# A change to a kernel

A Trainium2 kernel in Tile. Each change is traced through the code before it is run; then its result is given, and at the end why.

## The reference

~~~python
import jax, jax.numpy as jnp
from jax import lax
import numpy as np
D_MODEL = 2048
BATCH = 1
SEQ = 512
DEPTH = 2
DEC_BATCH = 8
DEC_SEQ = 16
PAST_LEN = 256
CHUNK = 64
N_A = DEPTH // 2
N_B = DEPTH - N_A
EXPAND_A = 2
E_A = EXPAND_A * D_MODEL
POOL_WINDOWS = (2, 4, 8, 16)
N_POOL_GROUPS = len(POOL_WINDOWS)
G_A = E_A // N_POOL_GROUPS
POOL_PAD = max(POOL_WINDOWS) - 1
N_HEADS = 16
HEAD_DIM = D_MODEL // N_HEADS
W_B = N_HEADS * HEAD_DIM
Q_BLOCK = 128
EPS = 1e-6
F_BIAS_MEAN = 3.0
kernel_name = 'yoco_pool_fox_streaming_step'
def rmsnorm(x, g):
    xf = x.astype(jnp.float32)
    r = lax.rsqrt(jnp.mean(xf * xf, axis=-1, keepdims=True) + EPS)
    return (xf * r).astype(x.dtype) * g
def pool_mix(u, prev, pos0, w_grp, scale):
    B, T, _ = u.shape
    full = jnp.concatenate([prev.astype(u.dtype), u], axis=1)
    cs = jnp.cumsum(full.astype(jnp.float32), axis=1)
    cs = jnp.pad(cs, ((0, 0), (1, 0), (0, 0)))
    end = cs[:, POOL_PAD + 1:]
    uf = u.astype(jnp.float32)
    pos = pos0 + jnp.arange(T)
    outs = []
    for g, w in enumerate(POOL_WINDOWS):
        sl = slice(g * G_A, (g + 1) * G_A)
        start = lax.slice_in_dim(cs, POOL_PAD + 1 - w, POOL_PAD + 1 - w + T, axis=1)[..., sl]
        cnt = jnp.minimum(pos + 1, w).astype(jnp.float32)
        d = (end[..., sl] - start) / cnt[None, :, None] - uf[..., sl]
        outs.append(jnp.einsum('btc,cd->btd', d, w_grp[g].astype(jnp.float32)))
    y = jnp.concatenate(outs, axis=-1) * scale.astype(jnp.float32)
    return y.astype(u.dtype), full[:, -POOL_PAD:]
def fox_attention(q, k, v, Fq, Fk, q_pos, k_pos):
    B, T, H, Dh = q.shape
    scale = HEAD_DIM ** -0.5
    Fk_t = jnp.transpose(Fk, (0, 2, 1))
    def block(args):
        qb, Fqb, pb = args
        s = jnp.einsum('bqhd,bkhd->bhqk', qb, k, preferred_element_type=jnp.float32) * scale
        s = s + jnp.transpose(Fqb, (0, 2, 1))[..., None] - Fk_t[:, :, None, :]
        mask = k_pos[None, :] <= pb[:, None]
        s = jnp.where(mask[None, None], s, -jnp.inf)
        p = jax.nn.softmax(s, axis=-1)
        o = jnp.einsum('bhqk,bkhd->bqhd', p.astype(v.dtype), v, preferred_element_type=jnp.float32)
        return o.astype(q.dtype)
    if T > Q_BLOCK and T % Q_BLOCK == 0:
        nb = T // Q_BLOCK
        qb = jnp.moveaxis(q.reshape(B, nb, Q_BLOCK, H, Dh), 1, 0)
        Fqb = jnp.moveaxis(Fq.reshape(B, nb, Q_BLOCK, H), 1, 0)
        pb = q_pos.reshape(nb, Q_BLOCK)
        o = lax.map(block, (qb, Fqb, pb))
        return jnp.moveaxis(o, 0, 1).reshape(B, T, H, Dh)
    return block((q, Fq, q_pos))
def trunk(x, pos0, pool_prev, past_k, past_v, past_logf, norm_a, w_in_a, w_grp_a, scale_a, w_out_a,
          norm_kv, w_kv, b_f, norm_b, w_in_b, w_out_b, norm_f):
    B, T, _ = x.shape
    new_pool = []
    for l in range(N_A):
        h = rmsnorm(x, norm_a[l])
        z = h @ w_in_a[l]
        u, gate = z[..., :E_A], z[..., E_A:]
        y, st = pool_mix(u, pool_prev[l], pos0, w_grp_a[l], scale_a[l])
        x = x + (y * jax.nn.silu(gate)) @ w_out_a[l]
        new_pool.append(st)
    hk = rmsnorm(x, norm_kv)
    kvf = hk @ w_kv
    k = kvf[..., :W_B].reshape(B, T, N_HEADS, HEAD_DIM)
    v = kvf[..., W_B:2 * W_B].reshape(B, T, N_HEADS, HEAD_DIM)
    logf = jax.nn.log_sigmoid(kvf[..., 2 * W_B:].astype(jnp.float32) + b_f.astype(jnp.float32))
    if past_k is None:
        k_all, v_all, logf_all = k, v, logf
    else:
        k_all = jnp.concatenate([past_k.astype(k.dtype), k], axis=1)
        v_all = jnp.concatenate([past_v.astype(v.dtype), v], axis=1)
        logf_all = jnp.concatenate([past_logf.astype(jnp.float32), logf], axis=1)
    F_all = jnp.cumsum(logf_all, axis=1)
    P = k_all.shape[1] - T
    q_pos = pos0 + jnp.arange(T)
    k_pos = jnp.arange(P + T)
    Fq = F_all[:, P:]
    for l in range(N_B):
        h = rmsnorm(x, norm_b[l])
        z = h @ w_in_b[l]
        q = z[..., :W_B].reshape(B, T, N_HEADS, HEAD_DIM)
        gate = z[..., W_B:]
        o = fox_attention(q, k_all, v_all, Fq, F_all, q_pos, k_pos).reshape(B, T, W_B)
        x = x + (o * jax.nn.silu(gate)) @ w_out_b[l]
    return rmsnorm(x, norm_f), k, v, logf, jnp.stack(new_pool)
def setup_inputs(seed: int = 0) -> dict:
    key = jax.random.key(seed)
    ks = jax.random.split(key, 20)
    f32 = jnp.float32
    nrm = lambda k, s: jax.random.normal(k, s, f32)
    return {
        'x_prompt': nrm(ks[0], (BATCH, SEQ, D_MODEL)),
        'x_sample': nrm(ks[1], (DEC_BATCH, DEC_SEQ, D_MODEL)),
        'cache_k': nrm(ks[2], (DEC_BATCH, PAST_LEN, N_HEADS, HEAD_DIM)),
        'cache_v': nrm(ks[3], (DEC_BATCH, PAST_LEN, N_HEADS, HEAD_DIM)),
        'cache_logf': jax.nn.log_sigmoid(F_BIAS_MEAN + nrm(ks[4], (DEC_BATCH, PAST_LEN, N_HEADS))),
        'state_pool': nrm(ks[5], (N_A, DEC_BATCH, POOL_PAD, E_A)),
        'norm_a': 1.0 + 0.02 * nrm(ks[6], (N_A, D_MODEL)),
        'w_in_a': nrm(ks[7], (N_A, D_MODEL, 2 * E_A)) * D_MODEL ** -0.5,
        'w_grp_a': nrm(ks[8], (N_A, N_POOL_GROUPS, G_A, G_A)) * G_A ** -0.5,
        'scale_a': 1.0 + 0.02 * nrm(ks[9], (N_A, E_A)),
        'w_out_a': nrm(ks[10], (N_A, E_A, D_MODEL)) * E_A ** -0.5,
        'norm_kv': 1.0 + 0.02 * nrm(ks[11], (D_MODEL,)),
        'w_kv': nrm(ks[12], (D_MODEL, 2 * W_B + N_HEADS)) * D_MODEL ** -0.5,
        'b_f': F_BIAS_MEAN + 0.1 * nrm(ks[13], (N_HEADS,)),
        'norm_b': 1.0 + 0.02 * nrm(ks[14], (N_B, D_MODEL)),
        'w_in_b': nrm(ks[15], (N_B, D_MODEL, 2 * W_B)) * D_MODEL ** -0.5,
        'w_out_b': nrm(ks[16], (N_B, W_B, D_MODEL)) * W_B ** -0.5,
        'norm_f': 1.0 + 0.02 * nrm(ks[17], (D_MODEL,)),
    }
def reference(x_prompt, x_sample, cache_k, cache_v, cache_logf, state_pool, norm_a, w_in_a, w_grp_a,
              scale_a, w_out_a, norm_kv, w_kv, b_f, norm_b, w_in_b, w_out_b, norm_f):
    pool_zero = jnp.zeros((N_A, x_prompt.shape[0], POOL_PAD, E_A), x_prompt.dtype)
    y_prompt, k_prompt, v_prompt, logf_prompt, pool_prompt = trunk(
        x_prompt, 0, pool_zero, None, None, None, norm_a, w_in_a, w_grp_a, scale_a, w_out_a,
        norm_kv, w_kv, b_f, norm_b, w_in_b, w_out_b, norm_f)
    y_sample, k_sample, v_sample, logf_sample, pool_sample = trunk(
        x_sample, cache_k.shape[1], state_pool, cache_k, cache_v, cache_logf, norm_a, w_in_a, w_grp_a,
        scale_a, w_out_a, norm_kv, w_kv, b_f, norm_b, w_in_b, w_out_b, norm_f)
    return (y_prompt, y_sample, k_prompt, v_prompt, logf_prompt, pool_prompt,
            k_sample, v_sample, logf_sample, pool_sample)
_drawn_inputs = setup_inputs
def setup_inputs(seed=0):
    import zlib
    import numpy as np
    out = dict(_drawn_inputs(seed))
    spreads = {}
    factors = {'cache_logf': 8.6,
     'norm_a': 2.772,
     'scale_a': 5.918,
     'norm_kv': 2.903,
     'norm_b': 8.0,
     'norm_f': 7.971}
    for name, (base, spread) in spreads.items():
        noise = np.random.default_rng([zlib.crc32(name.encode()), seed]).standard_normal(out[name].shape)
        drawn = base * np.exp(spread * noise) if base else spread * noise
        out[name] = __import__('jax').numpy.asarray(drawn.astype(out[name].dtype))
    for name, factor in factors.items():
        out[name] = (out[name] * factor).astype(out[name].dtype)
    return out
~~~

## The kernel

This version passes the check below. Parts that the changes do not touch are left out, as marked.

~~~python
import numpy as np
from contextlib import ExitStack
import concourse.bass as bass
import concourse.tile as tile
from concourse import mybir
from concourse._compat import with_exitstack
from concourse.masks import make_identity
F32 = mybir.dt.float32
F32R = mybir.dt.float32r
AF = mybir.ActivationFunctionType
ALU = mybir.AluOpType
AX = mybir.AxisListType
PSUM = bass.MemoryType.PSUM
DRAM = bass.MemoryType.DRAM
P = 128
D = 2048
KT = D // P
NP = 512
NB = 8
NI = 16
NS = NB * NI
NT = NP + NS
TT = NT // P
HALF = NT // 2
E_A = 4096
G_A = 1024
PAST = 256
H = 16
# ... lines 29 to 32 left out
UW = PAD + NP + NB * SEG
@with_exitstack
def tile_yoco_step(ctx, tc, i, o):
    nc = tc.nc
    dma = nc.sync.dma_start
    store = nc.sync.dma_start
    const = ctx.enter_context(tc.tile_pool(name="const", bufs=1))
    big = ctx.enter_context(tc.tile_pool(name="big", bufs=1))
    wp = ctx.enter_context(tc.tile_pool(name="wp", bufs=1))
    dram = ctx.enter_context(tc.tile_pool(name="dram", bufs=1, space=DRAM))
    def csel(t, view, pattern, op, fill, base, cm):
        nc.gpsimd.affine_select(out=view, in_=view, pattern=pattern, compare_op=op, fill=fill, base=base,
                                channel_multiplier=cm)
    def newton_rsqrt(pool, v, r, shape, tag):
        a = pool.tile(shape, F32, tag=tag, name=tag)
        nc.scalar.activation(a, v, AF.Sqrt)
        nc.vector.reciprocal(r, a)
        nc.vector.tensor_tensor(a, r, r, op=ALU.mult)
        nc.vector.tensor_tensor(a, a, v, op=ALU.mult)
        nc.vector.tensor_scalar(a, a, -0.5, 1.5, op0=ALU.mult, op1=ALU.add)
        nc.vector.tensor_tensor(r, r, a, op=ALU.mult)
    ident = const.tile([P, P], F32, name="ident")
    make_identity(nc, ident)
    ones = const.tile([P, P], F32, name="ones")
    nc.vector.memset(ones, 1.0)
# ... lines 58 to 65 stand in the diff
        nc.scalar.activation(hi, x, AF.Copy)
        nc.vector.tensor_tensor(lo, x, hi.bitcast(F32), op=ALU.subtract)
    def wchunk(src, nk, nn, scale=None):
        raw = wp.tile([P, nk, nn], F32, tag="raw", name="raw", bufs=4)
        dma(raw, src)
        if scale is not None:
            nc.vector.tensor_tensor(raw, raw, scale.unsqueeze(2).to_broadcast([P, nk, nn]), op=ALU.mult)
        hi = wp.tile([P, nk, nn], F32R, tag="whi", name="whi", bufs=3)
        lo = wp.tile([P, nk, nn], F32R, tag="wlo", name="wlo", bufs=3)
# ... lines 75 to 82 left out
    def tbank():
        return ps.tile([P, 512], F32, tag="t", name="tb", bufs=2)
    def transpose(out, x, n=P):
        nc.tensor.transpose(out, x, ident[:n, :n])
    win = i["w_in_a"][0].rearrange("(kt p) n -> p kt n", p=P)
    wkv = i["w_kv"].rearrange("(kt p) n -> p kt n", p=P)
# ... lines 89 to 91 left out
    xh = big.tile([P, KT, NT], F32R, tag="xh", name="xh")
    xl = big.tile([P, KT, NT], F32R, tag="xl", name="xl")
    acc = big.tile([P, KT, NT], F32, tag="acc", name="acc")
    with tc.tile_pool(name="pa", bufs=1) as pa, tc.tile_pool(name="psa", bufs=1, space=PSUM) as psa:
        count = [0]
        def psmm():
            count[0] += 1
# ... lines 99 to 124 stand in the diff
                transpose(tp[:, j, :], x[:, 4, j * P : (j + 1) * P])
            nc.vector.tensor_copy(acc[:, ks, NP:], tp)
            xg = pa.tile([P, 2, P], F32, tag="tmp", name="xg")
            nc.vector.tensor_tensor(xg, tp, na_c[:, ks].unsqueeze(2).to_broadcast([P, 2, P]), op=ALU.mult)
            split(xh[:, ks, NP:], xl[:, ks, NP:], xg)
            for j in range(2):
                k = 2 * e + j
                tp = tbank()
                for t in range(4):
                    transpose(tp[:, t * P : (t + 1) * P], x[:, t, j * P : (j + 1) * P])
                nc.scalar.activation(xh[:, k, :NP], tp, AF.Copy, scale=na_c[:, k : k + 1])
# ... lines 136 to 146 stand in the diff
            nc.vector.tensor_scalar(v, v, 1.0 / D, EPS, op0=ALU.mult, op1=ALU.add)
            rs = pa.tile([P, TT], F32, tag="s1", name="rs")
            newton_rsqrt(pa, v, rs, [P, TT], "pp")
            for t in range(TT):
                dg = pa.tile([P, P], F32, tag="us", name="dg")
                nc.vector.tensor_scalar_mul(dg, ident, rs[:, t : t + 1])
                pr = tbank()
                nc.tensor.matmul(pr[:, :P], ones, dg, start=True, stop=True)
                nc.vector.tensor_copy(R[:, t * P : (t + 1) * P], pr[:, :P])
        def gemm_pair(src, nkt, xs, hook=None):
            pp = [psmm(), psmm()]
            for c in range(nkt // 2):
                if hook is not None:
                    hook(c)
                wh, wl = wchunk(src[:, 2 * c : 2 * c + 2, :], 2, 2 * P)
                for b in range(2):
                    for k in range(2):
                        kk = 2 * c + k
                        xhi, xlo = xs(kk)
                        mm3(pp[b], wh[:, k, b * P : (b + 1) * P], wl[:, k, b * P : (b + 1) * P], xhi, xlo, kk == 0,
                            kk == nkt - 1)
            return pp
        def xs(k):
            return xh[:, k, :], xl[:, k, :]
        def u_pair(g, p, last, hook=None):
            c0 = g * G_A + p * 2 * P
            w = 2 << g
            pp = gemm_pair(win[:, :, c0 : c0 + 2 * P], KT, xs, hook)
# ... lines 175 to 177 left out
            for b in range(2):
                ub = pa.tile([P, UW], F32, tag="ub", name="ub")
# ... lines 180 to 219 left out
        def gate_pair(g, p):
            c0 = E_A + g * G_A + p * 2 * P
            pp = gemm_pair(win[:, :, c0 : c0 + 2 * P], KT, xs)
            sg = pa.tile([P, 2, NT], F32, tag="sg", name="sg")
# ... lines 224 to 227 left out
        def y_pair(g, p, sg):
            wg = i["w_grp_a"][0, g].rearrange("(kt p) n -> p kt n", p=P)
            pp = gemm_pair(wg[:, :, p * 2 * P : (p + 1) * 2 * P], 8, lambda k: (d8[0][:, k, :], d8[1][:, k, :]))
            mh = pa.tile([P, 2, NT], F32R, tag="mh", name="mh", bufs=2)
            ml = pa.tile([P, 2, NT], F32R, tag="ml", name="ml", bufs=2)
            for b in range(2):
                t = sg[:, b, :]
                e = g * 8 + p * 2 + b
                nc.vector.scalar_tensor_tensor(halves(t), pp[b][:, :, :HALF], sc_c[:, e : e + 1], halves(t), op0=ALU.mult,
                                               op1=ALU.mult)
                split(mh[:, b, :], ml[:, b, :], t)
            return mh, ml
        def out_pairs(g, p, m, after=None):
            k0 = g * 8 + p * 2
            for c in range(8):
                pp = gemm_pair(wout[:, k0 : k0 + 4, c * 2 * P : (c + 1) * 2 * P], 4,
                               lambda k: (m[k // 2][0][:, k % 2, :], m[k // 2][1][:, k % 2, :]))
                for b in range(2):
                    a = halves(acc[:, 2 * c + b, :])
                    nc.vector.tensor_tensor(a, pp[b][:, :, :HALF], a, op=ALU.add)
                    if after is not None:
                        after(2 * c + b)
# ... lines 250 to 259 stand in the diff
        for g in range(4):
            last = pa.tile([P, 8, PAD], F32, tag="pp", name="last")
            for p in range(4):
                u_pair(g, p, last, start if g + p == 0 else None)
                if pend is not None:
                    out_pairs(*pend)
                    pend = None
            m = []
            for p in range(4):
                sg = gate_pair(g, p)
# ... lines 270 to 272 left out
                m.append(y_pair(g, p, sg))
            pend = (g, 2, m)
        xh = big.tile([P, KT, NT], F32R, tag="xh", name="xh2")
        xl = big.tile([P, KT, NT], F32R, tag="xl", name="xl2")
        sq = pa.tile([P, NT], F32, tag="s0", name="sq")
        def after(k):
            split(xh[:, k, :], xl[:, k, :], acc[:, k, :])
            s = pa.tile([P, NT], F32, tag="tmp", name="sqk")
# ... lines 281 to 287 left out
        v = pa.tile([P, NT], F32, tag="ub", name="v2")
        for s in range(2):
            pr = tbank()
# ... lines 291 to 293 left out
    xres = dram.tile([P, TT, D], F32, name="xres")
    with ExitStack() as ctx2:
        pb = ctx2.enter_context(tc.tile_pool(name="pb", bufs=1))
# ... lines 297 to 300 left out
        scC = dram.tile([P, PAST], F32, name="scC")
        scN = dram.tile([H, NS], F32, name="scN")
        work = []
        def tick():
            while work:
                try:
                    next(work[0])
                    return
                except StopIteration:
                    work.pop(0)
        def proj(src, c0, scale, also=None):
            pp = ps.tile([P, 2, 512], F32, tag="mm", name="mmb", bufs=2)
# ... lines 313 to 322 left out
        def natural(t, n, p_out, s_out, h):
# ... lines 324 to 330 left out
            nc.scalar.activation(n[:, 4, :], b[:, :P], AF.Copy)
            store(p_out[0, :, h, :].rearrange("(t p) d -> p t d", p=P), n[:, :4, :])
            store(s_out[:, :, h, :].rearrange("b s d -> (b s) d"), n[:, 4, :])
        def k_block(h):
            pp = proj(wkv, h * P, nkv_c)
            kt = pb.tile([P, NT], F32, tag="kt", name="kt", bufs=2)
            nc.vector.tensor_tensor(halves(kt), pp[:, :, :HALF], halves(R), op=ALU.mult)
            kh = pb.tile([P, NP], F32R, tag="kh", name="kh")
            kl = pb.tile([P, NP], F32R, tag="kl", name="kl")
            split(kh, kl, kt[:, :NP])
            return kt, kh, kl
        def v_block(h, kt):
            kn = pb.tile([P, TT, P], F32, tag="kn", name="kn")
            pp = proj(wkv, D + h * P, nkv_c, natural(kt, kn, o["k_prompt"], o["k_sample"], h))
            vt = pb.tile([P, NT], F32, tag="vt", name="vt")
            nc.vector.tensor_tensor(halves(vt), pp[:, :, :HALF], halves(R), op=ALU.mult)
            return vt
        def v_rows(h, vt, v):
            vn = pb.tile([P, TT, P], F32, tag="vn", name="vn")
            yield from natural(vt, vn, o["v_prompt"], o["v_sample"], h)
            vh = pb.tile([P, 3, P], F32R, tag="vh", name="vh")
# ... lines 352 to 364 stand in the diff
                for n in range(2):
                    nc.tensor.matmul(pl[32 * q : 32 * q + 32, n, :HALF], wr[:, k, :], acc[:, k, n * HALF : (n + 1) * HALF],
                                     start=(k < 4), stop=(k >= 12))
            lt = pi.tile([P, NT], F32, name="lt")
            nc.vector.tensor_tensor(halves(lt), pl[:, :, :HALF], halves(R), op=ALU.mult)
            sel = pi.tile([P, H], F32, name="sel")
# ... lines 371 to 376 stand in the diff
            bf = pi.tile([P, H], F32, name="bf")
            dma(bf, i["b_f"].partition_broadcast(P))
            NZ = TT * H
            z = pi.tile([P, NZ], F32, name="z")
            nc.vector.tensor_tensor(z.rearrange("p (t h) -> p t h", h=H), pz[:, :NZ].rearrange("p (t h) -> p t h", h=H),
                                    bf.unsqueeze(1).to_broadcast([P, TT, H]), op=ALU.add)
            e = pi.tile([P, NZ], F32, name="e")
# ... lines 384 to 386 left out
            dn = pi.tile([P, NZ], F32, name="dn")
            nc.vector.tensor_scalar_add(dn, e, 2.0)
            nc.vector.reciprocal(dn, dn)
            nc.vector.tensor_tensor(e, e, dn, op=ALU.mult)
            q2 = pi.tile([P, NZ], F32, name="q2")
            nc.vector.tensor_tensor(q2, e, e, op=ALU.mult)
            nc.vector.tensor_scalar_mul(dn, q2, 1.0 / 15)
            for c in (13, 11, 9, 7, 5, 3):
                nc.vector.scalar_tensor_tensor(dn, dn, 1.0 / c, q2, op0=ALU.add, op1=ALU.mult)
            nc.vector.scalar_tensor_tensor(dn, dn, 1.0, e, op0=ALU.add, op1=ALU.mult)
            nc.vector.tensor_scalar_min(z, z, 0.0)
            lf = pi.tile([P, TT, H], F32, name="lf")
# ... lines 399 to 421 stand in the diff
            nc.tensor.matmul(pf[:, 64:128], ones, lfp, start=True, stop=True)
            car = pi.tile([P, 4, H], F32, name="car")
            nc.vector.tensor_copy(car, pf[:, 64:128].rearrange("p (t h) -> p t h", h=H))
            nc.vector.tensor_copy(Fq, pf[:, :64].rearrange("p (t h) -> p t h", h=H))
            for t in range(1, 4):
# ... lines 427 to 462 stand in the diff
                                 stop=True)
            transpose(pq[:H, 2 * P : 3 * P], fn)
            nc.vector.tensor_copy(FqS, pq[:, : 2 * H].rearrange("p (g h) -> p g h", h=H))
# ... lines 466 to 479 stand in the diff
        csel(cm, cm, [[-1, P]], ALU.is_ge, NEG, 0, 1)
        sm = pk.tile([P, 2, NB, NI], F32, name="sm")
        nc.gpsimd.memset(sm, 0.0)
        for g in range(2):
            csel(sm, sm[:, g], [[-32, NB], [-1, NI]], ALU.is_ge, NEG, 128 * g, 1)
            csel(sm, sm[:, g], [[32, NB], [0, NI]], ALU.is_ge, NEG, 31 - 128 * g, -1)
        smf = sm.rearrange("p g b s -> p g (b s)")
# ... lines 487 to 493 stand in the diff
            pp = proj(winb, h * P, nb_c, also)
            sc = float(P) ** -0.5
            nc.vector.scalar_tensor_tensor(qt[:, :HALF], pp[:, 0, :HALF], sc, R[:, :HALF], op0=ALU.mult, op1=ALU.mult)
            nc.vector.scalar_tensor_tensor(qt[:, HALF:], pp[:, 1, : NP - HALF], sc, R[:, HALF:NP], op0=ALU.mult,
                                           op1=ALU.mult)
            nc.vector.scalar_tensor_tensor(qs[:, :, :NI], pp[:, 1, NP - HALF : HALF].rearrange("p (b s) -> p b s", s=NI), sc,
                                           R[:, NP:].rearrange("p (b s) -> p b s", s=NI), op0=ALU.mult, op1=ALU.mult)
            qh = pk.tile([P, NP], F32R, tag="qh", name="qh")
            ql = pk.tile([P, NP], F32R, tag="ql", name="ql")
            split(qh, ql, qt)
            return qt, qh, ql, qs.rearrange("p b s -> p (b s)")
        def gate_block(h, also=None):
            sg = pb.tile([P, NT], F32, tag="vt", name="sgb")
            pp = proj(winb, D + h * P, nb_c, also)
            nc.vector.tensor_tensor(halves(sg), pp[:, :, :HALF], halves(R), op=ALU.mult)
            nc.scalar.activation(sg, sg, AF.Silu)
            if h == H - 1:
                while work:
                    tick()
            nc.vector.tensor_tensor(og[:, h, :], og[:, h, :], sg, op=ALU.mult)
        def load_keys(h):
            fk = pk.tile([P, NP], F32, tag="fk", name="fk")
            dma(fk, scP[h].partition_broadcast(P))
            fs = pk.tile([P, 2, PAST + NS], F32, tag="fs", name="fs")
            for q in range(4):
                dma(fs[32 * q : 32 * q + 32, :, :PAST],
                    scC.rearrange("(g q h) k -> q h g k", g=2, q=4)[q, h].partition_broadcast(32))
            for g in range(2):
                dma(fs[:, g, PAST:], scN[h].partition_broadcast(P))
            kc = pk.tile([P, 2 * NB, P], F32, tag="kc", name="kc")
            dma(kc, i["cache_k"][:, :, h, :].rearrange("b (k p) d -> p (b k) d", p=P))
            return fk, fs, kc
        def load_values(h):
            vc = pk.tile([P, 2 * NB, P], F32, tag="vc", name="vc")
            dma(vc, i["cache_v"][:, :, h, :].rearrange("b (k p) d -> p (b k) d", p=P))
            return vc
        def attn(h, kt, kh, kl, v, q_, fk, fs, kc, vc):
            def turn_keys(kct, g, b):
                a = tbank()
                for j in range(4):
                    transpose(a[:, j * P : (j + 1) * P], kc[:, 8 * g + 4 * b + j, :])
                dst = kct[:, b * 512 : (b + 1) * 512]
                if b % 2:
                    nc.scalar.activation(dst, a, AF.Copy)
                else:
                    nc.vector.tensor_copy(dst, a)
            def running(kct, g):
                sp = psb.tile([P, 512], F32, tag="s", name="sp", bufs=2)
                for q in range(4):
                    b = 4 * g + q
                    nc.tensor.matmul(sp[32 * q : 32 * q + 32, :PAST], qsf[:, 32 * b : 32 * b + 32],
                                     kct[:, q * PAST : (q + 1) * PAST], start=True, stop=True)
                nc.tensor.matmul(sp[:, PAST : PAST + NS], qsf[:, P * g : P * (g + 1)], kt[:, NP:NT], start=True, stop=True)
                nc.vector.scalar_tensor_tensor(s2[:, g, :], sp[:, : PAST + NS], FqS[:, g, h : h + 1], fs[:, g, :],
                                               op0=ALU.add, op1=ALU.subtract)
            def new(t):
# ... lines 550 to 558 left out
                s = pr[t]
                nc.vector.scalar_tensor_tensor(s, sp[:, :kw], Fq[:, t, h : h + 1], fk[:, :kw], op0=ALU.add,
                                               op1=ALU.subtract)
                nc.vector.tensor_tensor(s[:, ts], s[:, ts], cm, op=ALU.add)
                mx = pk.tile([P, 1], F32, tag="mx", name="mx", bufs=2)
                nc.vector.tensor_reduce(mx, s, axis=AX.X, op=ALU.max, negate=True)
                rw = pk.tile([P, 1], F32, tag="rw", name="rw", bufs=2)
                nc.scalar.activation(s, s, AF.Exp, bias=mx, accum_out=rw)
                nc.vector.reciprocal(rw, rw)
                nc.vector.tensor_scalar_mul(s, s, rw)
            def turn_new(t):
                kw = (t + 1) * P
                ts = slice(t * P, kw)
                a = tbank()
                for j in range(t + 1):
                    transpose(a[:, j * P : (j + 1) * P], pr[t][:, j * P : (j + 1) * P])
                n = min(t + 1, 3)
                av = a[:, : n * P].rearrange("p (j q) -> p j q", q=P)
                nc.scalar.activation(pth[:, :n, ts], av, AF.Copy)
                nc.vector.tensor_tensor(ptl[:, :n, ts], av, pth[:, :n, ts].bitcast(F32), op=ALU.subtract)
                if t == 3:
# ... lines 580 to 593 stand in the diff
            kct = pk.tile([P, NB * P], F32, tag="kct", name="kct")
            turn_keys(kct, 1, 0)
            yield
            turn_keys(kct, 1, 1)
            yield
            new(1)
            yield
            running(kct, 1)
            nc.vector.tensor_tensor(s2[:, :, PAST:], s2[:, :, PAST:], smf, op=ALU.add)
            mx = pk.tile([P, 2], F32, tag="mx2", name="mx2", bufs=2)
            nc.vector.tensor_reduce(mx, s2, axis=AX.X, op=ALU.max, negate=True)
            rw = pk.tile([P, 2], F32, tag="rw2", name="rw2", bufs=2)
            for g in range(2):
                nc.scalar.activation(s2[:, g, :], s2[:, g, :], AF.Exp, bias=mx[:, g : g + 1], accum_out=rw[:, g : g + 1])
            nc.vector.reciprocal(rw, rw)
            for g in range(2):
                nc.vector.tensor_scalar_mul(s2[:, g, :], s2[:, g, :], rw[:, g : g + 1])
            yield
            new(2)
# ... lines 613 to 625 stand in the diff
                    transpose(a[:, j * P : (j + 1) * P], s2[:, g, j * P : (j + 1) * P])
                nc.scalar.activation(pts[:, g].rearrange("p j n -> p (j n)"), a[:, : 3 * P], AF.Copy)
                yield
            turn_new(2)
            yield
            turn_new(3)
            yield
            vn, vh, vl = v
            po = psb.tile([P, 512], F32, tag="s", name="po", bufs=2)
            for g in range(2):
                for q in range(4):
                    for kb in range(2):
                        nc.tensor.matmul(po[32 * q : 32 * q + 32, g * P : (g + 1) * P], pts[:, g, kb, 32 * q : 32 * q + 32],
                                         vc[:, 2 * (4 * g + q) + kb, :], start=(kb == 0), stop=False)
# ... lines 640 to 646 stand in the diff
            for j in range(3):
                js = slice(j * P, NP)
                nc.tensor.matmul(op[:, js], vh[:, j, :], pth[:, j, js], start=(j == 0), stop=False)
                nc.tensor.matmul(op[:, js], vh[:, j, :], ptl[:, j, js], start=False, stop=False)
                nc.tensor.matmul(op[:, js], vl[:, j, :], pth[:, j, js], start=False, stop=False)
            nc.tensor.matmul(op[:, 3 * P :], vn[:, 3, :], pt3, start=False, stop=True)
            nc.scalar.activation(og[:, h, :NP], op, AF.Copy)
            a = tbank()
            for g in range(2):
                transpose(a[:, g * P : (g + 1) * P], ob[:, g, :])
            nc.scalar.activation(og[:, h, NP:].rearrange("p (b s) -> p b s", s=NI),
# ... lines 658 to 676 stand in the diff
    ol = big.tile([P, H, NT], F32R, tag="xl", name="ol")
    for h in range(H):
        split(oh[:, h, :], ol[:, h, :], og[:, h, :])
    yn = big.tile([P, TT, D], F32, tag="acc", name="yn")
    with tc.tile_pool(name="pc", bufs=1) as pc, tc.tile_pool(name="psc", bufs=1, space=PSUM) as psc:
        nf = pc.tile([P, D], F32, name="nf")
        dma(nf, i["norm_f"].partition_broadcast(P))
        ssq = pc.tile([P, TT, 4], F32, name="ssq")
# ... lines 685 to 689 left out
        def rows_done(out, t, n):
            y = yn[:, t, n * 512 : (n + 1) * 512]
            nc.vector.tensor_tensor(y, out, y, op=ALU.add)
            junk = pc.tile([P, 512], F32, tag="junk", name="junk", bufs=2)
            nc.scalar.activation(junk, y, AF.Square, accum_out=ssq[:, t, n : n + 1])
            nc.vector.tensor_tensor(y, y, nf[:, n * 512 : (n + 1) * 512], op=ALU.mult)
        def finish_rows(t):
            v = pc.tile([P, 1], F32, tag="v", name="v", bufs=2)
# ... lines 698 to 761 left out
~~~

## The check

Each version is built for the chip and then run in the instruction-level simulator with its race detector on. The run must end, and the outputs must be finite and agree with the reference within bounds. A version can fail by a data race, a semaphore race, a deadlock, NaN or inf, wrong values, a read of memory that it has not written, or a refusal by the build. The simulator fills memory that was never written with NaN and refuses most reads of bytes that still belong to an earlier tile. Tile gives a tile its slot at its first write; tiles of one tag take their slots in the order in which the code first writes them, while other ready work may be reordered; a deadlock over slots is found when the kernel is built. The race detector takes semaphore waits and drains, with what follows from them, as order. Queue order serves between TensorE's matmuls and transposes, except in the row-tile case below; on another engine it does not order a compute instruction's write after an earlier compute instruction's read, whatever the distance. It also counts as data races, when nothing orders them, two engines on one PSUM bank and 32-partition quadrant, reads included; two matmuls from different row tiles of one tiling mode into one bank and quadrant; and two Pool instructions in which different Q7 cores both read or both write the same 16 partitions, the cores being counted from each operand's start partition. A wait on an engine's compute instruction covers its earlier compute instructions. Most reads of SBUF or PSUM bytes last written under another tensor's name are refused, padding included.

## Change 1, to the kernel above

~~~diff
--- before.py
+++ after.py
@@ -58,8 +58,8 @@
     inv = const.tile([P, 16], F32, name="inv")
     for t in range(16):
         nc.vector.memset(inv[:, t : t + 1], 1.0 / (t + 1))
-    cols = const.tile([P, 96], F32, name="cols")
-    na_c, sc_c, nkv_c, nb_c, nf_c = cols[:, 0:16], cols[:, 16:48], cols[:, 48:64], cols[:, 64:80], cols[:, 80:96]
+    cols = const.tile([P, 80], F32, name="cols")
+    na_c, sc_c, nkv_c, nb_c = cols[:, 0:16], cols[:, 16:48], cols[:, 48:64], cols[:, 64:80]
     R = const.tile([P, NT], F32, name="R")
     ps = ctx.enter_context(tc.tile_pool(name="ps", bufs=1, space=PSUM))
     def split(hi, lo, x):
@@ -99,26 +99,28 @@
             if count[0] % 3 == 0:
                 return psa.tile([P, 2, 512], F32, tag="mmx", name="mmx")
             return ps.tile([P, 2, 512], F32, tag="mm", name="mm", bufs=2)
-        def load_rows():
+        def load_rows(names, c0):
             rows = pa.tile([96, P], F32, tag="s0", name="rows")
             r0 = 0
-            for nm in ("norm_a", "scale_a", "norm_kv", "norm_b", "norm_f"):
+            for nm in names:
                 v = i[nm] if len(i[nm].shape) == 1 else i[nm][0]
                 n = v.shape[0] // P
                 dma(rows[r0 : r0 + n, :], v.rearrange("(r c) -> r c", c=P))
                 r0 += n
             pc = tbank()
-            transpose(pc[:, :96], rows, 96)
-            nc.vector.tensor_copy(cols, pc[:, :96])
+            transpose(pc[:, :r0], rows[:r0, :], r0)
+            nc.vector.tensor_copy(cols[:, c0 : c0 + r0], pc[:, :r0])
         xq = [pa.tile([P, 4, TT, 256], F32, tag=t, name="xq") for t in ("dh", "dl")]
-        ssq = pa.tile([P, TT, 8], F32, tag="mh", name="ssq", bufs=2)
+        ssq = pa.tile([P, TT, 2], F32, tag="mh", name="ssq", bufs=2)
         def load_eighth(e):
             x = xq[e // 4][:, e % 4]
             cs = slice(e * 256, (e + 1) * 256)
             dma(x[:, 4, :], i["x_sample"].rearrange("b s d -> (b s) d")[:, cs])
             dma(x[:, :4, :], i["x_prompt"][0].rearrange("(t p) d -> p t d", p=P)[:, :, cs])
             if e == 0:
-                load_rows()
+                load_rows(("norm_a",), 0)
+            if e == 7:
+                load_rows(("scale_a", "norm_kv", "norm_b"), 16)
             ks = slice(2 * e, 2 * e + 2)
             tp = ps.tile([P, 2, P], F32, tag="t", name="tp", bufs=2)
             for j in range(2):
@@ -136,11 +138,10 @@
                 nc.vector.scalar_tensor_tensor(xl[:, k, :NP], tp, na_c[:, k : k + 1], xh[:, k, :NP].bitcast(F32),
                                                op0=ALU.mult, op1=ALU.subtract)
                 nc.vector.tensor_copy(acc[:, k, :NP], tp)
-        def squares(e):
-            x = xq[e // 4][:, e % 4]
+        def squares(q):
             for t in range(TT):
-                junk = pa.tile([P, 256], F32, tag="ub", name="junk")
-                nc.scalar.activation(junk, x[:, t, :], AF.Square, accum_out=ssq[:, t, e : e + 1])
+                junk = pa.tile([P, 4, 256], F32, tag="sg", name="junk")
+                nc.scalar.activation(junk, xq[q][:, :, t, :], AF.Square, accum_out=ssq[:, t, q : q + 1])
         def norm_rows():
             v = pa.tile([P, TT], F32, tag="st", name="v")
             nc.vector.tensor_reduce(v, ssq, axis=AX.X, op=ALU.add)
@@ -250,10 +251,9 @@
         d8 = []
         def start(c):
             load_eighth(c)
-            if c:
-                squares(c - 1)
+            if c % 4 == 3:
+                squares(c // 4)
             if c == 7:
-                squares(c)
                 norm_rows()
                 d8.extend(pa.tile([P, 8, NT], F32R, tag=t, name=t) for t in ("dh", "dl"))
         pend = None
@@ -352,13 +352,56 @@
             vl = pb.tile([P, 3, P], F32R, tag="vl", name="vl")
             split(vh, vl, vn[:, :3, :])
             v.extend((vn, vh, vl))
-        k0 = k_block(0)
-        vt0 = v_block(0, k0[0])
-        with tc.tile_pool(name="pi", bufs=1) as pi:
-            wr = pi.tile([P, KT, 32], F32, name="wr")
-            nc.gpsimd.memset(wr, 0.0)
-            dma(wr[:, :, :H], wkv[:, :, 2 * D : 2 * D + H])
-            nc.vector.tensor_tensor(wr[:, :, :H], wr[:, :, :H], nkv_c.unsqueeze(2).to_broadcast([P, KT, H]), op=ALU.mult)
+        def stream_rows(pi):
+            for t in range(TT):
+                for q in range(4):
+                    a = tbank()
+                    for j in range(4):
+                        transpose(a[:, j * P : (j + 1) * P], acc[:, 4 * q + j, t * P : (t + 1) * P])
+                    xr = pi.tile([P, 512], F32, tag="xr", name="xr", bufs=3)
+                    nc.scalar.activation(xr, a, AF.Copy)
+                    dma(xres[:, t, q * 512 : (q + 1) * 512], xr)
+                    yield
+        def forget(pi, wr):
+            tri = pi.tile([P, P], F32, name="tri")
+            nc.gpsimd.memset(tri, 1.0)
+            csel(tri, tri, [[1, P]], ALU.is_ge, 0.0, 0, -1)
+            btri = pi.tile([P, NB, NI], F32, name="btri")
+            nc.gpsimd.memset(btri, 1.0)
+            csel(btri, btri, [[16, NB], [1, NI]], ALU.is_ge, 0.0, 0, -1)
+            csel(btri, btri, [[-16, NB], [0, NI]], ALU.is_ge, 0.0, 0, 1)
+            bm = pi.tile([P, NB], F32, name="bm")
+            nc.gpsimd.memset(bm, 1.0)
+            csel(bm, bm, [[-16, NB]], ALU.is_ge, 0.0, 0, 1)
+            csel(bm, bm, [[16, NB]], ALU.is_ge, 0.0, 15, -1)
+            sel2 = pi.tile([P, 2, 4, 32], F32, name="sel2")
+            nc.gpsimd.memset(sel2, 0.0)
+            csel(sel2, sel2[:, :, :, :NI], [[-64, 2], [-16, 4], [-1, NI]], ALU.not_equal, 1.0, 0, 1)
+            cl = pi.tile([P, 2, NB, H], F32, name="cl")
+            for kb in range(2):
+                dma(cl[:, kb], i["cache_logf"][:, kb * P : (kb + 1) * P, :].rearrange("b p h -> p b h"))
+            cl0, cl1 = (cl[:, kb].rearrange("p b h -> p (b h)") for kb in range(2))
+            pcf = tbank()
+            nc.tensor.matmul(pcf[:, :P], tri, cl0, start=True, stop=True)
+            nc.tensor.matmul(pcf[:, P : 2 * P], ones, cl0, start=True, stop=False)
+            nc.tensor.matmul(pcf[:, P : 2 * P], tri, cl1, start=False, stop=True)
+            nc.tensor.matmul(pcf[:, 2 * P : 3 * P], ones, cl0, start=True, stop=False)
+            nc.tensor.matmul(pcf[:, 2 * P : 3 * P], ones, cl1, start=False, stop=True)
+            fc = pi.tile([P, 2, P], F32, name="fc")
+            nc.vector.tensor_copy(fc, pcf[:, : 2 * P].rearrange("p (k n) -> p k n", n=P))
+            tot = pi.tile([P, NB, H], F32, name="tot")
+            nc.vector.tensor_tensor(tot, pcf[:, 2 * P : 3 * P].rearrange("p (b h) -> p b h", h=H),
+                                    bm.unsqueeze(2).to_broadcast([P, NB, H]), op=ALU.mult)
+            tots = pi.tile([P, H], F32, name="tots")
+            nc.vector.tensor_reduce(tots, tot.rearrange("p b h -> p h b"), axis=AX.X, op=ALU.add)
+            yield
+            pft = tbank()
+            for kb in range(2):
+                transpose(pft[:, kb * P : (kb + 1) * P], fc[:, kb, :])
+            fcs = pi.tile([P, PAST], F32, name="fcs")
+            nc.vector.tensor_copy(fcs, pft[:, :PAST])
+            dma(scC, fcs)
+            yield
             pl = ps.tile([P, 2, 512], F32, tag="mm", name="pl", bufs=2)
             for k in range(KT):
                 q = k % 4
@@ -371,6 +414,7 @@
             nc.gpsimd.memset(sel, 0.0)
             for q in range(4):
                 csel(sel, sel, [[-1, H]], ALU.not_equal, 1.0, -32 * q, 1)
+            yield
             pz = tbank()
             for t in range(TT):
                 nc.tensor.matmul(pz[:, t * H : (t + 1) * H], lt[:, t * P : (t + 1) * P], sel, start=True, stop=True)
@@ -399,23 +443,9 @@
             nc.vector.scalar_tensor_tensor(lf.rearrange("p t h -> p (t h)"), dn, -2.0, z, op0=ALU.mult, op1=ALU.add)
             store(o["logf_prompt"][0].rearrange("(t p) h -> p t h", p=P), lf[:, :4, :])
             store(o["logf_sample"].rearrange("b s h -> (b s) h"), lf[:, 4, :])
-            tri = pi.tile([P, P], F32, name="tri")
-            nc.gpsimd.memset(tri, 1.0)
-            csel(tri, tri, [[1, P]], ALU.is_ge, 0.0, 0, -1)
-            btri = pi.tile([P, NB, NI], F32, name="btri")
-            nc.gpsimd.memset(btri, 1.0)
-            csel(btri, btri, [[16, NB], [1, NI]], ALU.is_ge, 0.0, 0, -1)
-            csel(btri, btri, [[-16, NB], [0, NI]], ALU.is_ge, 0.0, 0, 1)
-            bm = pi.tile([P, NB], F32, name="bm")
-            nc.gpsimd.memset(bm, 1.0)
-            csel(bm, bm, [[-16, NB]], ALU.is_ge, 0.0, 0, 1)
-            csel(bm, bm, [[16, NB]], ALU.is_ge, 0.0, 15, -1)
-            sel2 = pi.tile([P, 2, 4, 32], F32, name="sel2")
-            nc.gpsimd.memset(sel2, 0.0)
-            csel(sel2, sel2[:, :, :, :NI], [[-64, 2], [-16, 4], [-1, NI]], ALU.not_equal, 1.0, 0, 1)
-            cl = pi.tile([P, 2, NB, H], F32, name="cl")
-            for kb in range(2):
-                dma(cl[:, kb], i["cache_logf"][:, kb * P : (kb + 1) * P, :].rearrange("b p h -> p b h"))
+            yield
+            yield
+            yield
             pf = tbank()
             lfp = lf[:, :4, :].rearrange("p t h -> p (t h)")
             nc.tensor.matmul(pf[:, :64], tri, lfp, start=True, stop=True)
@@ -427,36 +457,18 @@
                 if t > 1:
                     nc.vector.tensor_tensor(car[:, t - 1], car[:, t - 1], car[:, t - 2], op=ALU.add)
                 nc.vector.tensor_tensor(Fq[:, t], Fq[:, t], car[:, t - 1], op=ALU.add)
+            yield
             ftp = tbank()
             for t in range(4):
                 transpose(ftp[:H, t * P : (t + 1) * P], Fq[:, t, :])
             fts = pi.tile([H, NP], F32, name="fts")
             nc.vector.tensor_copy(fts, ftp[:H, :])
             dma(scP, fts)
-            cl0, cl1 = (cl[:, kb].rearrange("p b h -> p (b h)") for kb in range(2))
-            pcf = tbank()
-            nc.tensor.matmul(pcf[:, :P], tri, cl0, start=True, stop=True)
-            nc.tensor.matmul(pcf[:, P : 2 * P], ones, cl0, start=True, stop=False)
-            nc.tensor.matmul(pcf[:, P : 2 * P], tri, cl1, start=False, stop=True)
-            nc.tensor.matmul(pcf[:, 2 * P : 3 * P], ones, cl0, start=True, stop=False)
-            nc.tensor.matmul(pcf[:, 2 * P : 3 * P], ones, cl1, start=False, stop=True)
-            fc = pi.tile([P, 2, P], F32, name="fc")
-            nc.vector.tensor_copy(fc, pcf[:, : 2 * P].rearrange("p (k n) -> p k n", n=P))
-            tot = pi.tile([P, NB, H], F32, name="tot")
-            nc.vector.tensor_tensor(tot, pcf[:, 2 * P : 3 * P].rearrange("p (b h) -> p b h", h=H),
-                                    bm.unsqueeze(2).to_broadcast([P, NB, H]), op=ALU.mult)
-            tots = pi.tile([P, H], F32, name="tots")
-            nc.vector.tensor_reduce(tots, tot.rearrange("p b h -> p h b"), axis=AX.X, op=ALU.add)
-            pft = tbank()
-            for kb in range(2):
-                transpose(pft[:, kb * P : (kb + 1) * P], fc[:, kb, :])
-            fcs = pi.tile([P, PAST], F32, name="fcs")
-            nc.vector.tensor_copy(fcs, pft[:, :PAST])
-            dma(scC, fcs)
             pn = tbank()
             nc.tensor.matmul(pn[:, :H], btri.rearrange("p b s -> p (b s)"), lf[:, 4, :], start=True, stop=True)
             fn = pi.tile([P, H], F32, name="fn")
             nc.vector.tensor_tensor(fn, pn[:, :H], tots, op=ALU.add)
+            yield
             pq = tbank()
             for g in range(2):
                 nc.tensor.matmul(pq[:, g * H : (g + 1) * H], sel2[:, g].rearrange("p a b -> p (a b)"), fn, start=True,
@@ -466,14 +478,6 @@
             fns = pi.tile([H, NS], F32, name="fns")
             nc.vector.tensor_copy(fns, pq[:H, 2 * P : 3 * P])
             dma(scN, fns)
-            for t in range(TT):
-                for q in range(4):
-                    a = tbank()
-                    for j in range(4):
-                        transpose(a[:, j * P : (j + 1) * P], acc[:, 4 * q + j, t * P : (t + 1) * P])
-                    xr = pi.tile([P, 512], F32, tag="xr", name="xr", bufs=3)
-                    nc.scalar.activation(xr, a, AF.Copy)
-                    dma(xres[:, t, q * 512 : (q + 1) * 512], xr)
         pk = ctx2.enter_context(tc.tile_pool(name="pk", bufs=1))
         cm = pk.tile([P, P], F32, name="cm")
         nc.gpsimd.memset(cm, 0.0)
@@ -487,7 +491,6 @@
         qss = [pk.tile([P, NB, 32], F32, name=f"qs{j}") for j in range(2)]
         for t in qss:
             nc.gpsimd.memset(t, 0.0)
-        og = big.tile([P, H, NT], F32, tag="acc", name="og")
         def q_block(h, also=None):
             qt = pk.tile([P, NP], F32, tag="qt", name="qt")
             qs = qss[h % 2]
@@ -580,14 +583,15 @@
                     nc.scalar.activation(pt3, a[:, 3 * P :], AF.Copy)
             kct = pk.tile([P, NB * P], F32, tag="kct", name="kct")
             turn_keys(kct, 0, 0)
-            yield
+            if h:
+                yield
             turn_keys(kct, 0, 1)
             yield
             while not q_:
                 yield
             qt, qh, ql, qsf = q_
-            s2 = pk.tile([P, 2, PAST + NS], F32, tag="s2", name="s2")
-            pr = [pk.tile([P, (t + 1) * P], F32, tag=f"p{t}", name="pr") for t in range(4)]
+            s2 = pk2.tile([P, 2, PAST + NS], F32, tag="s2", name="s2")
+            pr = [pk2.tile([P, (t + 1) * P], F32, tag=f"p{t}", name="pr") for t in range(4)]
             running(kct, 0)
             new(0)
             yield
@@ -613,13 +617,13 @@
             yield
             new(3)
             yield
-            pth = pk.tile([P, 3, NP], F32R, tag="pth", name="pth")
-            ptl = pk.tile([P, 3, NP], F32R, tag="ptl", name="ptl")
+            pth = pk2.tile([P, 3, NP], F32R, tag="pth", name="pth")
+            ptl = pk2.tile([P, 3, NP], F32R, tag="ptl", name="ptl")
             turn_new(0)
             turn_new(1)
-            pt3 = pk.tile([P, P], F32, tag="p0", name="pt3")
-            yield
-            pts = pk.tile([P, 2, 3, P], F32, tag="pts", name="pts")
+            pt3 = pk2.tile([P, P], F32, tag="p0", name="pt3")
+            yield
+            pts = pk2.tile([P, 2, 3, P], F32, tag="pts", name="pts")
             for g in range(2):
                 a = tbank()
                 for j in range(3):
@@ -640,7 +644,7 @@
                 nc.tensor.matmul(po[:, g * P : (g + 1) * P], pts[:, g, 2, :], vn[:, 4, :], start=False, stop=True)
                 if g == 0:
                     yield
-            ob = pk.tile([P, 2, P], F32, tag="ob", name="ob")
+            ob = pk2.tile([P, 2, P], F32, tag="ob", name="ob")
             nc.vector.tensor_copy(ob, po[:, : 2 * P].rearrange("p (g d) -> p g d", g=2))
             yield
             op = psb.tile([P, 512], F32, tag="s", name="op", bufs=2)
@@ -658,19 +662,51 @@
                                  a[:, : 2 * P].rearrange("p (b s) -> p b s", s=32)[:, :, :NI], AF.Copy)
             yield
         with tc.manual_schedule(engines={mybir.EngineType.PE}):
-            ks_, vt = k0, vt0
+            with tc.tile_pool(name="pi", bufs=1) as pi:
+                wr = pi.tile([P, KT, 32], F32, name="wr")
+                nc.gpsimd.memset(wr, 0.0)
+                dma(wr[:, :, :H], wkv[:, :, 2 * D : 2 * D + H])
+                nc.vector.tensor_tensor(wr[:, :, :H], wr[:, :, :H], nkv_c.unsqueeze(2).to_broadcast([P, KT, H]), op=ALU.mult)
+                rows = stream_rows(pi)
+                fg = forget(pi, wr)
+                ks_ = k_block(0)
+                work.append(rows)
+                vt = v_block(0, ks_[0])
+                work.clear()
+                next(fg)
+                next(rows)
+                next(rows)
+                next(fg)
+                next(fg)
+                v, q_ = [], []
+                keys, vc = load_keys(0), load_values(0)
+                def both(*gens):
+                    for a in gens[0]:
+                        for g in gens[1:]:
+                            next(g, None)
+                        yield
+                    for g in gens[1:]:
+                        for a in g:
+                            yield
+                work.append(both(fg, rows))
+                q_.extend(q_block(0, v_rows(0, vt, v)))
+                while work:
+                    tick()
+            pk2 = ctx2.enter_context(tc.tile_pool(name="pk2", bufs=1))
+            og = big.tile([P, H, NT], F32, tag="acc", name="og")
             for h in range(H):
-                keys = load_keys(h)
                 if h:
+                    keys = load_keys(h)
                     ks_ = k_block(h)
                     vt = v_block(h, ks_[0])
-                v, q_ = [], []
-                rows_ = v_rows(h, vt, v)
-                if 0 < h < H - 1:
-                    gate_block(h - 1, rows_)
-                vc = load_values(h)
+                    v, q_ = [], []
+                    rows_ = v_rows(h, vt, v)
+                    if h < H - 1:
+                        gate_block(h - 1, rows_)
+                    vc = load_values(h)
                 work.append(attn(h, *ks_, v, q_, *keys, vc))
-                q_.extend(q_block(h, None if 0 < h < H - 1 else rows_))
+                if h:
+                    q_.extend(q_block(h, None if h < H - 1 else rows_))
             gate_block(H - 2)
             gate_block(H - 1)
     oh = big.tile([P, H, NT], F32R, tag="xh", name="oh")
~~~

### Trace

1. The diff, in order.
 - `cols` shrinks from 96 to 80 columns and `nf_c` goes.
 - `load_rows(names, c0)` is called twice, using tag "s0" and one `tbank()` each.
 - `ssq` becomes [P, TT, 2]. `squares(q)` covers four eighths, with `junk` on tag "sg".
 - `start` calls `squares` at c = 3 and c = 7.
 - The "pi" work becomes the generators `stream_rows` and `forget`. The cache part (`scC`) moves ahead of the `pl` matmuls.
 - `og` (tag "acc") is declared later.
 - `attn` skips one yield at h = 0. `s2`, `pr`, `pth`, `ptl`, `pt3`, `pts` and `ob` move to pool `pk2`.
 - The head 0 prologue moves inside `manual_schedule`: `k_block`, `v_block`, `next(fg)` and `next(rows)` calls, `load_keys(0)`, `load_values(0)`, `q_block`, then a drain of `work`.

2. Are all 80 columns written? The first call loads norm_a: 2048/128 = 16 rows into `cols[:, 0:16]`. The second loads 32 + 16 + 16 = 64 rows into `cols[:, 16:80]`. The transposes are [16,128] with `ident[:16,:16]` and [64,128] with `ident[:64,:64]`, giving [128,16] and [128,64]. `na_c` is read at e = 0 after the first copy in code order. `sc_c` is read in `y_pair`, after c = 7. The columns are complete.

3. Does `squares(q)` read only loaded data? At c = 3, `load_eighth(3)` has just been traced, so `xq[0][:, 0..3]` is whole. At c = 7, `xq[1]` is whole. The operand `xq[q][:, :, t, :]` is [P,4,256], matching `junk`. ScalarE can read SBUF and write its accumulator there. `ssq[:, t, q]` gets both columns for all five t before `norm_rows` reduces them. `junk` takes 4096 B in a tag whose `sg` tile takes 2*640*4 = 5120 B, and its writes precede those of the first `gate_pair`. `d8` takes "dh" and "dl" only after the last `squares`, as written.

4. Does `pi` beside `pk` add a space problem? The `pi` tags visible are wr 2048, lt 2560, xr 6144, fts 2048, tri 512, btri 512, sel2 1024, cl 1024, fc 1024, fcs 1024, tot 512, fns 512, car 256, five 320 B tiles and a few small ones, about 21 KB. `pk2` holds 3072 + 5120 + 6144 + 6144 + 3072 + 1024 = 24576 B and opens after `pi` closes. These 24576 B were formerly in `pk`, so the peak is that of the old layout. The `pi` phase lies below it, leaving aside small tiles in omitted lines.

5. Can `og` overwrite `acc` too early? `og` is first written by `attn(0)`, after `while work: tick()` has traced all of `both(fg, rows)`. The last readers of `acc`, the `pl` matmuls and the transposes into `xr`, are therefore already in the program. `og` and `pk2` are closure names bound before the first `attn` body runs. Tile makes the slot wait on those readers.

6. Can `next(rows)` raise StopIteration? `rows` has 5*4 = 20 yields. It is driven during `v_block(0, ...)` by ticks in `proj`, whose lines are left out. With one tick per k tile there would be 16, and 18 after the two explicit calls. `work.clear()` drops only the list entry. Nothing printed shows exhaustion.

7. Where does `forget` stand after each explicit advance?
 - First `next(fg)`: masks, `cl`, `pcf`, `fc`, `tot`, `tots`, then yield.
 - Second: `pft`, `fcs`, `dma(scC, fcs)`, then yield.
 - Third: the `pl` matmuls, `lt`, `sel`, then yield.
 The rest has not been traced: `pz`, `lf`, `pf`, `Fq`, then `dma(scP, fts)`, then `pn`, `pq`, `FqS` and `dma(scN, fns)`.

8. Who writes the three scratch tensors before head 0 reads them? The next lines are `v, q_ = [], []` and `keys, vc = load_keys(0), load_values(0)`. `load_keys` is a plain function, so its body runs at once:
 - `dma(fk, scP[h].partition_broadcast(P))`;
 - four reads of `scC`;
 - for g in 0, 1, `dma(fs[:, g, PAST:], scN[h].partition_broadcast(P))`.
 `scC` has been written by the second `next(fg)`. Is `scP` written? Its writer, `dma(scP, fts)`, sits after the lf yield, two further yields, and the carry yield. `fg` is resumed only through `work.append(both(fg, rows))`, which comes after `load_keys(0)`. So the program order is read of `scP`, then its write.

9. Is the same true of `scN`? It is declared by `scN = dram.tile([H, NS], F32, name="scN")`, a fresh scratch tile. Its one printed writer is `dma(scN, fns)`, the last statement of `forget`. That runs during `q_block(0, ...)` or the drain, again after the reads. The declaration of `scP` is in omitted lines, but `scN` suffices alone.

10. Could dependency tracking or scheduling put the write first? Tile records dependencies from the traced access order. A read followed by a write becomes a WAR edge, which makes the write wait for the read. It never turns the read into a consumer of the later write. `manual_schedule` names only PE and supplies no such edge. Before the change, `load_keys(h)` stood in the head loop, after the whole "pi" block had issued both stores, so its RAW edges existed. That ordering has gone for head 0. The read reaches DRAM bytes nobody has written.

11. Would the stale values be harmless? `running` subtracts `fs[:, g, :]`, all 384 columns, and `new(t)` subtracts `fk[:, :kw]`. Both use the head 0 tiles, which are never reloaded because `load_keys(h)` is under `if h:`. NaN scores would spread through the softmax, so masking cannot hide them. The unwritten read comes before that arithmetic.

12. Remaining places. `Fq` and `FqS` are fully written by the end of the drain, before `attn(0)` is first advanced, since it is appended in the later loop. The skipped yield at h = 0 changes pacing only. `v` is filled by `v_rows` through `also`, whose exhaustion rests on the omitted `proj` lines.

13. Forecast. The column split, `squares`, the space and the `og` reuse each close. The head 0 prefetch does not: `load_keys(0)` reads `scP` and `scN` before their only visible writers, on every schedule. The first symptom expected is a read of never-written memory. NaN downstream, or a build complaint about an unallocated tile, is a less direct form of the same fault.

Verdict before the run: it reads memory that it has not written, or goes out of bounds (chance of passing: 4 in 100).

### Result

The version produced NaN or inf.

~~~text
NonfiniteError: scP_15441 has 65536 nan elements, 100%
~~~

## Trying a fix

Step 8 found it: `load_keys(0)` broadcasts `scP` before `forget` stores it. The message's 65536 elements fit that read, 128 partitions by 512 keys. `scN` (step 9) has the same slip. Both need the read traced after the drain of `work`; `load_values(0)` can stay early.

~~~diff
--- before.py
+++ after.py
@@ -680,5 +680,5 @@
                 next(fg)
                 v, q_ = [], []
-                keys, vc = load_keys(0), load_values(0)
+                vc = load_values(0)
                 def both(*gens):
                     for a in gens[0]:
@@ -696,6 +696,6 @@
             og = big.tile([P, H, NT], F32, tag="acc", name="og")
             for h in range(H):
+                keys = load_keys(h)
                 if h:
-                    keys = load_keys(h)
                     ks_ = k_block(h)
                     vt = v_block(h, ks_[0])
~~~

By the end of the drain `forget` is finished, so `scP`, `scC` and `scN` all have writers traced before every `load_keys` call, and each read waits for its store. Later heads keep their order, and no tile or byte is added. The tiles `fk`, `fs` and `kc` keep their slots in `pk`. The main risk is a second fault, such as wrong values or a race in the interleaved prologue, that the NaN stop hid. Chance of passing: 88 in 100.

The patched version passed the check.

The run confirms that reading the scratch after the drain clears the NaN, and nothing hidden showed behind it; the patched version was not run on a chip. The patch moves the reads of `scP` and `scN` together and the message names only `scP`, so the fault of `scN` rests on the code alone. Before the run the text said that both reads must be traced after the drain of `work`; that is stricter than needed, since it is enough that each is traced after its own store. It gives up the early `cache_k` load of head 0, which needs no scratch and could have stayed beside `load_values(0)` with `load_keys` split. The rest of the change stays.

## Why change 1 failed

The deciding rule comes from Tile's access history, which follows the order in which the code is traced: a store traced after a read waits for that read and never feeds it. Before the change `load_keys(h)` stood in the head loop, behind the whole "pi" block. A chip would be harmed too (not run): head 0 would subtract whatever DRAM held, and `if h:` means it is never reloaded.

The trace in hindsight. The cause was reached, but the form of the failure was ranked wrongly. Steps 7 and 8 decided it and hold: they place the scratch reads after the third `next(fg)` and before the store to `scP`.

Step 13 expected first "a read of never-written memory" and called "NaN downstream" a less direct form. The run reported NaN, yet not downstream: it was in `scP` itself, before any score arithmetic.

The recounts hold: 24576 B for `pk2`, 384 columns, 20 yields. Steps 6 and 12 rested on the left-out lines of `proj`, and step 4 left out small tiles. The patched version leaves those parts alone, so its pass supports them but does not prove them line by line.

To carry over. When a block that writes tiles, in DRAM or on chip, becomes a generator, count its `next` calls up to each write and compare with every read of those tiles called in between. A plain loader function has its reads traced at the call, and Tile will not order them after a write traced later.
